# A change to a kernel

A Trainium2 kernel in raw Bass. Each change is traced through the code before it is run; then its result is given, and at the end why.

## The inputs

From the reference program:

~~~python
D_MODEL = 1024
BATCH = 1
SEQ = 1024
DEPTH = 1
HEAD_DIM = 64
POOL_WINDOWS = (2, 4, 8, 16)
POOL_GROUP_DIM = D_MODEL // 16
POOL_DIM = len(POOL_WINDOWS) * POOL_GROUP_DIM
ATTN_GROUPS = ((128, 1), (512, 4), (2048, 16))
N_ATTN_HEADS = (D_MODEL - POOL_DIM) // HEAD_DIM
HEADS_PER_GROUP = N_ATTN_HEADS // len(ATTN_GROUPS)
ATTN_DIM = N_ATTN_HEADS * HEAD_DIM
D_MIX = POOL_DIM + ATTN_DIM
D_IN = POOL_DIM + 3 * ATTN_DIM
D_FF = 64 * int(math.ceil(8 * D_MODEL / (3 * 64)))
RMS_EPS = 1e-6
kernel_name = "hymba_pool_dilated_alibi_macaron"
_drawn_inputs = setup_inputs
def setup_inputs(seed: int = 0) -> dict:
    key = jax.random.key(seed)
    ks = jax.random.split(key, 20)
    f32 = jnp.float32
    def nrm(k, shape, fan_in):
        return jax.random.normal(k, shape, f32) * (fan_in ** -0.5)
    def gain(k, n):
        return 1.0 + 0.02 * jax.random.normal(k, (DEPTH, n), f32)
    return {
        "x": jax.random.normal(ks[0], (BATCH, SEQ, D_MODEL), f32),
        "g_ffn1_pre": gain(ks[1], D_MODEL),
        "w1_gate": nrm(ks[2], (DEPTH, D_MODEL, D_FF), D_MODEL),
        "w1_up": nrm(ks[3], (DEPTH, D_MODEL, D_FF), D_MODEL),
        "w1_down": nrm(ks[4], (DEPTH, D_FF, D_MODEL), D_FF),
        "g_ffn1_post": gain(ks[5], D_MODEL),
        "g_mix_pre": gain(ks[6], D_MODEL),
        "w_in": nrm(ks[7], (DEPTH, D_MODEL, D_IN), D_MODEL),
        "w_pool_lin": nrm(ks[8], (DEPTH, len(POOL_WINDOWS), POOL_GROUP_DIM, POOL_GROUP_DIM), POOL_GROUP_DIM),
        "pool_scale": gain(ks[9], POOL_DIM),
        "w_out": nrm(ks[10], (DEPTH, D_MIX, D_MODEL), D_MIX),
        "g_mix_post": gain(ks[11], D_MODEL),
        "g_ffn2_pre": gain(ks[12], D_MODEL),
        "w2_gate": nrm(ks[13], (DEPTH, D_MODEL, D_FF), D_MODEL),
        "w2_up": nrm(ks[14], (DEPTH, D_MODEL, D_FF), D_MODEL),
        "w2_down": nrm(ks[15], (DEPTH, D_FF, D_MODEL), D_FF),
        "g_ffn2_post": gain(ks[16], D_MODEL),
    }
def setup_inputs(seed=0):
    import zlib
    import numpy as np
    out = dict(_drawn_inputs(seed))
    spreads = {}
    factors = {'g_ffn1_pre': 3.802,
     'g_ffn1_post': 5.631,
     'g_mix_pre': 3.698,
     'pool_scale': 12.003,
     'g_mix_post': 11.96,
     'g_ffn2_pre': 20.5,
     'g_ffn2_post': 36.563}
    for name, (base, spread) in spreads.items():
        noise = np.random.default_rng([zlib.crc32(name.encode()), seed]).standard_normal(out[name].shape)
        drawn = base * np.exp(spread * noise) if base else spread * noise
        out[name] = __import__('jax').numpy.asarray(drawn.astype(out[name].dtype))
    for name, factor in factors.items():
        out[name] = (out[name] * factor).astype(out[name].dtype)
    return out
~~~

## The kernel

This version passes the check below. Parts that the changes do not touch are left out, as marked.

~~~python
from contextlib import ExitStack
import numpy as np
import concourse.bass as bass
from concourse import mybir
F32 = mybir.dt.float32
F32R = mybir.dt.float32r
ALU = mybir.AluOpType
ACT = mybir.ActivationFunctionType
AX = mybir.AxisListType
P = 128
SEQ, D = 1024, 1024
HALF = SEQ // 2
HT = HALF // P
NT = SEQ // P
DT = D // P
FF = 64 * -(-8 * D // (3 * 64))
HEAD = 64
NGROUP, HPG = 3, 4
POOL_DIM = D // 4
POOL_WINDOWS = (2, 4, 8, 16)
DILATION = (1, 4, 16)
# ... lines 22 to 27 stand in the diff
PAD = max(POOL_WINDOWS) // 2
SLOPES = [float(np.float32(2.0 ** (-8.0 * (i + 1) / N_HEADS))) for i in range(N_HEADS)]
STAT_EXP = 7
POOL_STEPS = 1 + 2 * (2 + 4) + 4 * len(POOL_WINDOWS)
GP, PAIRS, PROD, HALF_D = 10, 11, 7, DT // 2
# ... lines 33 to 35 left out
X_T, Y_T, Z_T = range(3)
FIRST_G = [(X_T, 0), (Y_T, 0), (Z_T, 0)], [(Z_T, 1), (X_T, 1), (Y_T, 1)]
# ... lines 38 to 43 left out
TAIL_AT = {(X_T, 0): 0, (Y_T, 0): 1, (Z_T, 0): 2, (Z_T, 1): 7, (X_T, 1): 8, (Y_T, 1): 9}
TAIL_BANK = {(X_T, 0): 7, (Y_T, 0): 6, (Z_T, 0): 7, (Z_T, 1): 1, (X_T, 1): 5, (Y_T, 1): 1}
FIRST_STEPS = M_AT[2, 0]
G_BANK = (0, 1, 2, 3, 0, 1, 3)
OP_A11, OP_A12, OP_S2, OP_S3, OP_S1, OP_A22, OP_S4 = range(7)
OP_A21 = OP_S2
X_OP = (OP_A11, OP_S2, OP_S3, OP_S1, OP_A12, OP_A22, OP_S4)
# ... lines 51 to 60 left out
TURN1_BANK, TURN2_BANK = (6, 0, 2, 4), (2, 0, 2, 6)
# ... lines 62 to 80 left out
LAST_PARTS = [(slice(0, D),)] * (HT - 1) + [(slice(0, HALF), slice(HALF, D))]
RAW_SLOTS = 4
IN_UNITS = (POOL_DIM + 3 * N_HEADS * HEAD) // P
OUT_UNITS = DT
# ... lines 85 to 87 left out
G0, D0 = [_starts[0], _starts[5]], [_starts[1], _starts[6]]
# ... lines 89 to 93 left out
_groups = [2 + 6 * a + 2 * g + e for g in range(NGROUP) for a in range(3) for e in range(2)]
IN_COLS = [_groups + [0, 1], [0, 1] + _groups]
Q_FFN, Q_MIX = (0, 16), 8
R_FFN, R_MIX = (0, 16), 8
# ... lines 98 to 104 stand in the diff
    (7, "mid"): [("step", 1)], (8, "mid"): [("step", 2)],
    (8, "end"): [("v", b) for b in range(0, 4)],
    (9, "mid"): [("between", 0)],
    (9, "end"): [("step", 3)],
# ... lines 109 to 129 left out
TR_NAT, TR_ROWS, TR_END = (10, 21), 22, 36
# ... lines 131 to 152 left out
def layer_program(nc, io, out, xs1, xs2):
    hd = nc.dram_tensor("hd_dram", (PROD, PAIRS, P, HALF), F32).ap()
    ctx = ExitStack()
    with ctx:
# ... lines 157 to 163 left out
        def sem(name):
            return ctx.enter_context(nc.semaphore(name))
# ... lines 166 to 169 left out
        neg_half = sb("neg_half", [P, 1])
        ss1, ms1, r1, ss2, ms2, r2 = (sb(n, [P, NT]) for n in ("ss1", "ms1", "r1", "ss2", "ms2", "r2"))
# ... lines 172 to 176 left out
        raw = sb("raw", [P, RAW_SLOTS, D])
# ... lines 178 to 187 left out
        xg = over(0, "xg", [P, 7, 2, HALF_D, HALF], F32R)
        tail_w = [over(kb, f"tail_w{kb}", [P, 2, D], F32R) for kb in (96, 104, 64)]
        g_post_r = over(72, "g_post_r", [P, D])
        g_pre_r = over(76, "g_pre_r", [P, D])
# ... lines 192 to 204 left out
        y0 = over(112, "y0", [P, HT, D])
# ... lines 206 to 232 left out
        ps = ctx.enter_context(nc.psum_tensor("ps", [P, 8, 512], F32))
# ... lines 234 to 242 left out
        hi_done = sem("hi_done")
        lo_done = sem("lo_done")
# ... lines 245 to 253 left out
        y_act = sem("y_act")
        y_dve = sem("y_dve")
        mix_act = sem("mix_act")
        mix_dve = sem("mix_dve")
        mix_fin = sem("mix_fin")
# ... lines 259 to 264 stand in the diff
        tail_done = sem("tail_done")
        pad_done = sem("pad_done")
        shi_done = sem("shi_done")
        slo_done = sem("slo_done")
        ident_in = sem("ident_in")
# ... lines 270 to 273 left out
        g0_in = sem("g0_in")
# ... lines 275 to 286 left out
        sq2_done = sem("sq2_done")
        ms2_done = sem("ms2_done")
        r2_done = sem("r2_done")
# ... lines 290 to 292 left out
        xlo_done = sem("xlo_done")
# ... lines 294 to 374 left out
        def y_tile(i):
            return y0[:, i, :] if i < HT else y1[:, i - HT, :]
# ... lines 377 to 434 left out
        def _(sp):
# ... lines 436 to 468 left out
            def gate_up(p):
                load_unit(p, 0)
                load_unit(p, 1)
                store_tail(p)
                for n in range(2, UNITS):
                    load_unit(p, n)
                    if n >= 4 and n % 2 == 0:
                        store_h(p, n // 2 - 2)
                store_h(p, GP - 2)
            def load_operand(p, d):
# ... lines 479 to 481 left out
                else:
                    sp.wait_ge(used, G0[p] + G_STEPS - (5 if d < 4 else 4))
                sp.wait_ge(h_out, 16 * PROD * (PAIRS * p + j + 1))
                sp.dma_start(st_op[:, d % ST, 0:HALF], hd[q, j, :, :]).then_inc(st_in[d % ST], 16)
            def load_down(p, b, g):
                j0, j1 = W_GROUPS[g]
                w, cols = io[f"w{p + 1}_down"], slice(b % 2 * HALF, (b % 2 + 1) * HALF)
                if j0 == 0:
                    rows = (P, TAIL)[b // 2]
                    r0 = TAIL0 + b // 2 * P
                    sp.dma_start(wd_block(b, 0)[0:rows, :], w[r0:r0 + rows, cols]).then_inc(wd_in[b][g], 16)
# ... lines 493 to 495 left out
                sp.dma_start(dst, rows[b // 2]).then_inc(wd_in[b][g], 16)
            def down(p):
# ... lines 498 to 500 left out
                sp.wait_ge(used, end - 4)
# ... lines 502 to 505 left out
                sp.wait_ge(used, end - 3)
                for g in (2, 3, 4):
                    load_down(p, B22, g)
                sp.wait_ge(used, end)
# ... lines 510 to 520 left out
            def load_proj(u, dst, src):
                k = u - IN_U0[0]
                sp.wait_ge(lo_done, D0[0] if k < RAW_SLOTS else u - RAW_SLOTS + 1)
                sp.dma_start(dst(raw[:, k % RAW_SLOTS, :]), src).then_inc(p_loaded[k % RAW_SLOTS], 16)
            def project():
                for hf in (0, 1):
                    for l, col in enumerate(IN_COLS[hf]):
                        load_proj(IN_U0[hf] + l, lambda ap: ap.rearrange("p (a f) -> p a f", a=DT),
                                  io["w_in"].rearrange("(a p) f -> p a f", p=P)[:, :, col * P:(col + 1) * P])
                for n in range(3 * OUT_UNITS):
                    l = n % OUT_UNITS
# ... lines 532 to 546 stand in the diff
                load_tail(1, t)
            gate_up(1)
            down(1)
            for n, (i, c) in enumerate((i, c) for i in range(HT) for c in LAST_PARTS[i]):
                sp.wait_ge(last_dve, n + 1)
                sp.dma_start(out[HALF + i * P:HALF + (i + 1) * P, c], y1[:, i, c]).then_inc(last_out, 16)
            sp.wait_ge(last_out, 16 * (NT + 1))
        @block.scalar
        def _(act):
            def hi_tail(p, t):
                if p:
                    act.wait_ge(tr_done, TR_END)
                act.wait_ge(tail_in[t], (16, 16, 32)[t] * (p + 1))
                act.activation(tail_w[t][:, 0, :], raw[:, t, :], ACT.Copy).then_inc(hi_done, 1)
            def hi_g(p, m):
# ... lines 562 to 564 left out
                elif p:
                    act.wait_ge(used, G0[1])
# ... lines 567 to 572 left out
                act.activation(small(m % RING, 0), src, ACT.Copy).then_inc(hi_done, 4 if m == M_FRONT - 1 else 1)
            def hi_d(p, d):
                q, j = divmod(d, PAIRS)
                hi = d_ops(p, d)[0]
                if p and d in (LATE0, LATE0 + 1):
                    act.wait_ge(lo_done, D0[p] + PAIRS * (PROD - 1))
                elif p and d > LATE0:
                    act.wait_ge(used, D0[p] + d - LATE + 1)
                else:
                    act.wait_ge(used, G0[p] + G_STEPS - 4 + 2 * d if d < 3 else D0[p] + d - 2)
# ... lines 583 to 592 left out
                a.then_inc(hi_done, 1)
            def hi_proj(u):
# ... lines 595 to 603 left out
                act.activation(big(out_slot(u), 0), raw[:, k % RAW_SLOTS, :], ACT.Copy)\
                   .then_inc(hi_done if u < OUT_U0 else w_hi_done, 1)
            squares = [0, 0]
            def x_load(r):
# ... lines 608 to 610 left out
                if r in (0, 1):
                    act.wait_ge(lo_done, D0[0])
                if r in (R_MIX, R_MIX + 1):
                    act.wait_ge(pT_done, NTILES)
                if r in (R_FFN[1], R_FFN[1] + 1):
                    act.wait_ge(lo_done, D0[1])
# ... lines 617 to 620 left out
            def x_store(r):
# ... lines 622 to 624 left out
                act.dma_start(dst, y_tile(i)).then_inc(x_out[r % 2] if r < R_FFN[1] else last_out, 16)
            def sq1(r, junk, ready):
# ... lines 627 to 629 left out
                wait(act, sq2_done, squares[0])
                squares[1] = r + 1
                act.activation(junk, y_tile(i), ACT.Square, accum_out=ss1[:, i:i + 1]).then_inc(sq1_done, 1)
# ... lines 633 to 639 left out
            def sq2(q, junk):
                i = q % NT
                if q < NT:
                    act.wait_ge(x0_in[i], 16)
                else:
                    act.wait_ge(xnew_done, q - NT + 1)
# ... lines 646 to 652 stand in the diff
                    act.wait_ge(sq2_done, q - HT + NT)
                for b, dst in enumerate(x_split(q, 0)):
                    a = act.activation(dst, x_turned(bank, b), ACT.Copy)
                a.then_inc(xhi_done, 1)
            def x_copy(q, bank, late=False):
                if late:
# ... lines 659 to 664 stand in the diff
                        act.wait_ge(xlo_done, Q_FFN[p] + HT + i + 1)
                    else:
                        act.wait_ge(s14_done, 2 * (HT * p + i) + (1 if o == OP_S1 else 2))
                    if i == 0 and o != OP_S3:
                        act.wait_ge(used, G0[p] + TAIL_AT[(Z_T, 1) if o == OP_S1 else (Y_T, 1)] + 1)
                    if i == 0 and o == OP_S1:
                        act.wait_ge(tail_done, 4 * p + 2)
                    act.activation(xg[:, o, 0, :, i * P:(i + 1) * P], s_sum(o, i).rearrange("p (a c) -> p a c", a=HALF_D),
                                   ACT.Copy).then_inc(shi_done, 1)
            def silu_tail(p, t, half):
                act.wait_ge(used, G0[p] + TAIL_AT[t, half] + 1)
                src, rows = ps[:, TAIL_BANK[t, half], :], P if t == X_T else TAIL
                if half == 1:
                    act.wait_ge(slo_done, N_S * p + S_NO[OP_S3, 2])
                dst = tail_operand({(X_T, 0): 0, (X_T, 1): 2, (Z_T, 0): 3, (Z_T, 1): 1}[t, half])
                act.activation(dst[0:rows, :], src[0:rows, :], ACT.Silu).then_inc(tail_act, 1)
                if t == Z_T:
                    n = 3 * (2 * p + half) + (3 if half == 0 else 2)
                    if half == 0:
                        act.wait_ge(xn_done, Q_FFN[p] + NT)
                    act.activation(up_rows(half)[TAIL:P, :], src[TAIL:P, :], ACT.Copy).then_inc(tail_act, 1)
                    act.wait_ge(tail_act, n)
                    act.dma_start(up_rows(half)[0:TAIL, :], up_rows(half)[TAIL:P, :]).then_inc(up_in, 16)
            def keep_m1(p, n):
# ... lines 689 to 691 left out
                act.activation(m1b[:, n % 2, :], ps[:, g_bank(n, 0), :], ACT.Copy).then_inc(m1_done, 1)
# ... lines 693 to 744 left out
            def gate_up(p):
                first_steps(p)
                m = len(FIRST_M)
                for n in range(2, UNITS):
                    for k in range(PROD):
                        if m + 5 < M_STEPS:
                            hi_g(p, m + 5)
                        elif m in (M_STEPS - 4, M_STEPS - 2):
                            hi_d(p, (m - M_STEPS + 4) // 2)
                        if k == 0:
                            keep_m1(p, n)
                            if n % 2:
                                silu(p, n - 1, 3)
                        if k == 4 and n % 2 == 0:
                            silu(p, n, 0)
                            silu(p, n, 1)
                        if k == 6 and n % 2 == 0:
                            silu(p, n, 2)
                        m += 1
# ... lines 764 to 812 left out
            def project_in(hf):
                u0 = IN_U0[hf]
                for l in range(IN_UNITS):
# ... lines 816 to 837 left out
                    src, scale = ps[:, 4 * (1 - hf) + l % 2, :], 1.0
# ... lines 839 to 845 left out
                    else:
                        g, a, e = (col - 2) // 2 % 3, (col - 2) // 6, col % 2
                        if a == 0:
                            scale = QK_SCALE
# ... lines 850 to 866 left out
            def items(todo):
                for what, n in todo:
# ... lines 869 to 878 left out
                    elif what == "pool":
                        tt, c, b = n // 2, n % 2, POOL_NO[n]
                        act.wait_ge(tr_done, b + 1)
                        act.activation(mixT[:, tt, c * HALF:(c + 1) * HALF], ps[:, TR_BANK[b], :], ACT.Copy,
                                       scale=pool_scale[:, tt:tt + 1]).then_inc(tr_act, 1)
# ... lines 884 to 909 left out
            def out_x_hi(n):
# ... lines 911 to 916 left out
                act.activation(hs_out[0][:, n % 3, 0:x.shape[-1]], x, ACT.Copy).then_inc(hi_done, 1)
# ... lines 918 to 920 left out
            def evac_mix(part):
                for b, i in enumerate(OUT_TILES[part]):
                    if b < len(OUT_TILES[part]) - 1:
                        act.wait_ge(mix_fin, sum(len(t) - 1 for t in OUT_TILES[:part]) + b + 1)
                    else:
                        act.wait_ge(used, OUT_U0 + OUT_UNITS * (part + 1))
                    act.activation(y_tile(i)[:, 0:HALF], ps[:, 2 * b, :], ACT.Copy).then_inc(mix_act, 1)
            def project_out():
                x_load(R_MIX)
                x_load(R_MIX + 1)
                for n in range(3 * OUT_UNITS - 1):
# ... lines 932 to 937 left out
                    for i in range(HT):
                        if n == OUT_TURN[i]:
                            x_hi(Q_FFN[1] + i, 6)
                            x_copy(Q_FFN[1] + i, 6)
                    for i in range(EARLY):
                        if n == OUT_SQ1[i]:
                            sq1(R_MIX + i, junk_f[:, :], mixed)
                        if n == OUT_SQ2[i]:
                            x_store(R_MIX + i)
                            x_load(R_MIX + i + 2)
                            sq2(Q_FFN[1] + i, junk_f[:, :])
                    if n >= 3 * OUT_UNITS - 3:
                        hi_tail(1, n - 3 * OUT_UNITS + 3)
            def last_mixed():
# ... lines 952 to 954 left out
                hi_tail(1, Z_T)
                for i in range(EARLY, NT - 1):
# ... lines 957 to 959 left out
                    sq2(Q_FFN[1] + i, junk_f[:, :])
            def last_tiles():
                for i in range(HT):
                    act.wait_ge(y_dve, evac_count(DVE_EVAC, 1, PROD - 1, i, 0))
# ... lines 964 to 979 stand in the diff
            x_copy(2, TURN1_BANK[2], late=True)
            sq2(5, junk_0[:, 5, :])
            x_copy(3, TURN1_BANK[3], late=True)
            sq2(6, junk_0[:, 6, :])
            sq2(7, junk_0[:, 7, :])
            hi_tail(0, Z_T)
            gate_up(0)
# ... lines 987 to 993 left out
            gate_up(1)
# ... lines 995 to 997 left out
        def _(dve):
            def lo_tail(p, t):
                dve.wait_ge(hi_done, G0[p] + t + 1)
                dve.tensor_tensor(tail_w[t][:, 1, :], raw[:, t, :], tail_w[t][:, 0, :].bitcast(F32), ALU.subtract)\
                   .then_inc(lo_done, 1)
            def lo_g(p, m):
                n, k = M_ORDER[m]
                dve.wait_ge(hi_done, g_step(p, n, k))
                src = t_tile(n, T_AT[k]) if k in T_AT else w_block(n, {0: B11, 4: B21, 6: B22}[k])
                dve.tensor_tensor(small(m % RING, 1), src, small(m % RING, 0).bitcast(F32), ALU.subtract)\
                   .then_inc(lo_done, 4 if m == M_FRONT - 1 else 1)
            def lo_d(p, d):
                q, j = divmod(d, PAIRS)
                dve.wait_ge(hi_done, D0[p] + d + 1)
# ... lines 1012 to 1018 left out
                a.then_inc(lo_done, 1)
# ... lines 1020 to 1022 left out
            def lo_proj(u):
                dve.wait_ge(hi_done, u + 1)
                w_lo(u).then_inc(lo_done, 1)
# ... lines 1026 to 1037 left out
            def x_norm(q, g_pre):
                i = q % NT
                dst = xn_tile(q // Q_FFN[1], i)
                dve.wait_ge(r2_done, q + 1)
                if q >= NT and not (q >= Q_FFN[1] and i >= 6):
                    x_stored(dve, q - NT)
                dve.scalar_tensor_tensor(out=dst, in0=y_tile(i), scalar=r2[:, i:i + 1], in1=g_pre[:, :], op0=ALU.mult,
                                         op1=ALU.mult).then_inc(xn_done, 1)
            def x_lo(q, bank, copied=False):
                dve.wait_ge(xhi_done, q + 1)
                if copied:
                    dve.wait_ge(xcopy_done, HT * (q // Q_FFN[1]) + q % NT + 1)
                hi = x_split(q, 0)
                for b, dst in enumerate(x_split(q, 1)):
                    a = dve.tensor_tensor(dst, x_turned(bank, b), hi[b].bitcast(F32), ALU.subtract)
                a.then_inc(xlo_done, 1)
# ... lines 1054 to 1171 left out
            def gate_up(p):
                first_steps(p)
                m = len(FIRST_M)
                for n in range(2, UNITS):
                    for k in range(PROD):
                        if m + 4 < M_STEPS:
                            lo_g(p, m + 4)
                        if k == 1:
                            combine(p, n, 1)
                        if k == 2:
                            combine(p, n, 2)
                        if k == 3:
                            combine(p, n, 3)
                        if k == 4 and n % 2:
                            times_up(p, n, 0)
                            times_up(p, n, 1)
                        if m == M_STEPS - 2:
                            lo_d(p, 1)
                        if k == 5:
                            combine(p, n, 4)
                            if n % 2:
                                times_up(p, n, 2)
                        if k == 6:
                            combine(p, n, 5)
                            if n % 2:
                                times_up(p, n, 3)
                        if m == M_STEPS - 3:
                            lo_d(p, 0)
                        m += 1
                dve.wait_ge(u_done, 5 * PAIRS * (p + 1) - 3)
                for x in (6, 7, 8):
                    if x == 8:
                        lo_d(p, 2)
                    a, op, b = U_SUMS[x - 4]
                    dve.wait_ge(h_done, 4 * GP * p + 4 * (GP - 1) + max(a, b) + 1)
                    dve.tensor_tensor(h_operand(x), hst[:, a, :], hst[:, b, :], ALU.add if op == "+" else ALU.subtract)\
                       .then_inc(u_done, 1)
# ... lines 1209 to 1450 left out
            def last_mixed():
# ... lines 1452 to 1460 left out
                x_norm(Q_FFN[1] + 5, g_pre_r)
                x_new(R_MIX + 7)
                x_norm(Q_FFN[1] + 6, g_pre_r)
                x_norm(Q_FFN[1] + 7, g_pre_r)
            def last_tiles():
                dve.wait_ge(x_last_in, 16)
                def finish(i):
# ... lines 1468 to 1470 left out
                    for c in LAST_PARTS[i]:
                        y = y1[:, i, c]
                        dve.scalar_tensor_tensor(out=y, in0=y, scalar=r1[:, HT + i:HT + i + 1], in1=x_last[:, i, c],
                                                 op0=ALU.mult, op1=ALU.add).then_inc(last_dve, 1)
                for i in range(HT):
# ... lines 1476 to 1478 left out
                    y, c = y_at(C22, i), slice(HT + i, HT + i + 1)
                    dve.wait_ge(sq1_done, R_FFN[1] + HT + i + 1)
                    dve.wait_ge(msa_done, i + 1)
                    dve.tensor_scalar(ms1[:, c], ss1[:, c], 4.0 / D, msa[:, i:i + 1], ALU.mult, ALU.add)\
# ... lines 1483 to 1496 stand in the diff
            lo_tail(0, Z_T)
            x_norm(6, g_pre_r)
            x_norm(7, g_pre_r)
            gate_up(0)
# ... lines 1501 to 1507 left out
            gate_up(1)
# ... lines 1509 to 1511 left out
        def _(pool):
            pool.memset(neg_half[:, :], -0.5).then_inc(zeroed, 1)
            pool.wait_ge(zeroed, 1)
            def rstd(ss, ms, r, i, ms_done, n, half):
                f = 4.0 if half else 1.0
                c = slice(i, i + 1)
                pool.tensor_scalar(ms[:, c], ss[:, c], f / D, f * RMS_EPS, ALU.mult, ALU.add).then_inc(ms_done, 1)
                pool.wait_ge(ms_done, n + 1)
                return pool.tensor_tensor(r[:, c], ms[:, c], neg_half[:, :], ALU.pow)
            def scale_of_y(r):
                pool.wait_ge(sq1_done, r + 1)
# ... lines 1523 to 1529 stand in the diff
                if pre_of:
                    pool.dma_start(pre_to[:, :], io[pre_of].to_broadcast([P, D])).then_inc(g_in, 16)
            def t_add(p, n, t):
                if n:
                    pool.wait_ge(lo_done, g_step(p, n - 1, T_USER[t]))
# ... lines 1535 to 1548 left out
            def tail_sums(p):
                for x, (a, op, b) in enumerate(U_SUMS):
# ... lines 1551 to 1555 left out
                    pool.tensor_tensor(tail_operand(4 + x), tail_operand(a), tail_operand(b),
                                       ALU.add if op == "+" else ALU.subtract).then_inc(u_done, 1)
            def h_sums(p, j):
                for x, (a, op, b) in enumerate(U_SUMS[:2] if j == GP - 1 else U_SUMS):
                    pool.wait_ge(h_done, 4 * (GP * p + j) + max(a, b) + 1)
                    pool.tensor_tensor(h_operand(4 + x), hst[:, a, :], hst[:, b, :],
                                       ALU.add if op == "+" else ALU.subtract).then_inc(u_done, 1)
# ... lines 1563 to 1577 left out
            def gate_up(p):
                first_steps(p)
                for n in range(2, UNITS):
                    for t in (0, 2, 1, 3):
                        t_add(p, n, t)
                    if n % 2 == 0:
                        h_sums(p, n // 2 - 1)
                pool.wait_ge(used, G0[p] + G_STEPS - 4)
                pad(p, 3, wd_block(B22, 0), t_done, len(T_LIST) * (p + 1))
                h_sums(p, GP - 1)
                pool.wait_ge(used, G0[p] + G_STEPS - 3)
                pad(p, 4, wd_block(B21, 0), u_done, 5 * PAIRS * (p + 1))
# ... lines 1590 to 1615 left out
            def pooling():
# ... lines 1617 to 1624 left out
                for tt in range(2):
                    src, dst = u_pad[:, tt, :], wins[0][:, :]
                    for lvl in range(2 * tt + 2):
                        w = POOL_WINDOWS[lvl]
                        s = w // 2
                        step(pool.tensor_tensor(dst[:, 0:END - s], src[:, 0:END - s], src[:, s:END], ALU.add))
                        step(pool.tensor_copy(dst[:, END - s:END], src[:, END - s:END]))
                        if lvl >= 2 * tt:
                            rows = slice(lvl % 2 * HEAD, (lvl % 2 + 1) * HEAD)
# ... lines 1634 to 1648 left out
            def pool_weights():
                pool.wait_ge(used, IN_U0[1])
                pool.memset(sel_w[:, :, :], 0.0).then_inc(zeroed, 1)
                pool.wait_ge(zeroed, 2)
# ... lines 1653 to 1659 stand in the diff
            for i in range(HT, NT):
                scale_of_y(R_FFN[0] + i)
                scale_x(Q_MIX + i)
            pool_weights()
# ... lines 1664 to 1670 left out
            for n, at in enumerate((HI_AT, LO_AT_ROW)):
                r = slice(at, at + N_HEADS)
                pool.tensor_copy(spread_w[r, :].rearrange("p (h e) -> p h e", e=HEAD),
                                 ident[r, r].rearrange("p (h o) -> p h o", o=1)
                                 .to_broadcast([N_HEADS, N_HEADS, HEAD])).then_inc(spread_in, 1)
                pool.wait_ge(spread_in, n + 1)
            pool.wait_ge(pv_done, NTILES)
            gains(g_post_r, "g_mix_post", g_pre_r, "g_ffn2_pre")
            for n in POOL_LO:
                u = OUT_U0 + n
                pool.wait_ge(w_hi_done, n + 1)
                pool.tensor_tensor(big(out_slot(u), 1), raw[:, (u - IN_U0[0]) % RAW_SLOTS, :],
# ... lines 1683 to 1699 left out
            for i in range(HT):
                c = slice(HT + i, HT + i + 1)
                pool.wait_ge(ms1_done, R_FFN[1] + HT + i + 1)
                pool.tensor_tensor(r1[:, c], ms1[:, c], neg_half[:, :], ALU.pow).then_inc(r1_done, 1)
        @block.tensor
        def _(pe):
            def turn_x(q, bank):
                pe.wait_ge(xn_done, q + 1)
                i = q % NT
                if q < Q_MIX + HT:
                    if q >= Q_MIX and i >= 2:
                        pe.wait_ge(xlo_done, q - 1)
                elif q != Q_FFN[1]:
                    pe.wait_ge(xlo_done, q)
                src = y_tile(q % NT)
                for a in range(DT):
                    mm = pe.transpose(ps[:, bank + a // 4, a % 4 * P:(a % 4 + 1) * P], src[:, a * P:(a + 1) * P],
                                      ident[:, :])
                mm.then_inc(xT_done, 1)
# ... lines 1719 to 1721 left out
            def turn_second(p, i):
# ... lines 1723 to 1727 left out
                elif i == 2:
                    pe.wait_ge(xlo_done, q - 1)
                elif p == 0:
                    pe.wait_ge(xlo_done, 3 - i)
                    pe.wait_ge(xcopy_done, 3 - i)
# ... lines 1733 to 1736 left out
                for a in range(DT):
                    mm = pe.transpose(ps[:, bank + a // 4, a % 4 * P:(a % 4 + 1) * P], src[:, a * P:(a + 1) * P],
                                      ident[:, :])
                mm.then_inc(xT_done, 1)
            def tail_product(p, t, half):
                s = TAIL_AT[t, half]
                bank = TAIL_BANK[t, half]
                if s == 0:
                    pe.wait_ge(hi_done, G0[p] + 1)
                    pe.wait_ge(xhi_done, Q_FFN[p] + HT)
                elif half == 0:
                    pe.wait_ge(lo_done, G0[p] + t + 1)
                else:
# ... lines 1750 to 1756 stand in the diff
                elif s == 2:
                    pe.wait_ge(tail_act, 6 * p + 1)
                elif s == 9:
                    pe.wait_ge(tail_act, 6 * p + 5)
                acc = ps[:, bank, :]
                hi, lo = (tail_w[t][:, part, :].rearrange("p (a f) -> p a f", a=DT) for part in (0, 1))
                if s == 0:
# ... lines 1764 to 1777 stand in the diff
                    o = ((OP_A11, OP_A12), (OP_A21, OP_A22))[half][a // HALF_D]
                    x_hi, x_lo = xg[:, o, 0, a % HALF_D, :], xg[:, o, 1, a % HALF_D, :]
                    pe.matmul(acc, hi[:, a, :], x_hi, start=(a == 0), stop=False)
                    pe.matmul(acc, hi[:, a, :], x_lo, start=False, stop=False)
                    mm = pe.matmul(acc, lo[:, a, :], x_hi, start=False, stop=(a == DT - 1))
                mm.then_inc(used, 1)
            def product(p, m):
                n, k = M_ORDER[m]
                bank, slot, o = g_bank(n, k), m % RING, X_OP[k]
                pe.wait_ge(lo_done, g_step(p, n, k))
                if n == 0 and o not in (OP_A11, OP_A12, OP_A22):
                    pe.wait_ge(slo_done, N_S * p + S_NO[o, HT - 1])
                if n < 2:
                    if (n, k) == (0, 0):
                        if p == 0:
                            pe.wait_ge(xcopy_done, HT)
# ... lines 1794 to 1813 left out
                hi, lo = small(slot, 0), small(slot, 1)
                acc = ps[:, bank, :]
                more = k in (4, 6)
                for a in range(HALF_D):
                    x_hi, x_lo = xg[:, o, 0, a, :], xg[:, o, 1, a, :]
                    pe.matmul(acc, hi[:, a, :], x_hi, start=(a == 0 and not more), stop=False, skip_group_check=more)
                    pe.matmul(acc, hi[:, a, :], x_lo, start=False, stop=False, skip_group_check=more)
                    mm = pe.matmul(acc, lo[:, a, :], x_hi, start=False, stop=(a == HALF_D - 1), skip_group_check=more)
                mm.then_inc(used, 1)
            def gate_up(p):
                for t, half in FIRST_G[0]:
                    tail_product(p, t, half)
                    if t in TURN2_AFTER:
                        turn_second(p, TURN2_AFTER[t])
                for m in range(M_FRONT):
                    product(p, m)
                    if m + 3 in TURN2_AFTER:
                        turn_second(p, TURN2_AFTER[m + 3])
                for t, half in FIRST_G[1]:
                    tail_product(p, t, half)
                for m in range(M_FRONT, M_STEPS):
                    product(p, m)
            def down(p):
                for d in range(D_STEPS):
# ... lines 1838 to 1854 left out
                    for i in range(HT):
                        if j == 0 and q >= 2:
                            bank_left(p, q, i)
                        mm = tile_product(p, d, i)
# ... lines 1859 to 1867 left out
            def tile_product(p, d, i):
                q, j = divmod(d, PAIRS)
                (hi, lo), top = d_ops(p, d), q in ON_TOP
                acc, at = ps[:, d_bank(q, i), :], slice(i * P, (i + 1) * P)
# ... lines 1872 to 1876 left out
            def last_steps():
# ... lines 1878 to 1881 left out
                for i in range(HT):
                    for d in range(LATE0 + (2 if i < 2 else 0), D_STEPS):
                        if i == 0:
                            pe.wait_ge(lo_done, D0[1] + d + 1)
                        mm = tile_product(1, d, i)
# ... lines 1887 to 1890 left out
            def weights_by_x(u, half, bank, mid=()):
                pe.wait_ge(lo_done, u + 1)
                hi = big(out_slot(u), 0).rearrange("p (a f) -> p a f", a=DT)
                lo = big(out_slot(u), 1).rearrange("p (a f) -> p a f", a=DT)
                for a in range(DT):
                    if a == DT // 2:
                        items(mid)
                    x_hi, x_lo = xe[half][:, 0, a, :], xe[half][:, 1, a, :]
                    pe.matmul(ps[:, bank, :], hi[:, a, :], x_hi, start=(a == 0), stop=False)
                    pe.matmul(ps[:, bank, :], hi[:, a, :], x_lo, start=False, stop=False)
                    mm = pe.matmul(ps[:, bank, :], lo[:, a, :], x_hi, start=False, stop=(a == DT - 1))
# ... lines 1902 to 1922 left out
            def turn_v(v):
# ... lines 1924 to 1932 left out
                for e in range(2):
                    for w in range(2):
                        k0 = (2 * c + e) * P
                        mm = pe.transpose(ps[:, bank, (2 * e + w) * P:(2 * e + w + 1) * P],
# ... lines 1937 to 1950 left out
            def scores(n):
# ... lines 1952 to 1960 left out
                for h in range(HPG):
# ... lines 1962 to 1966 left out
                    mm = pe.matmul(ps[:, s_banks(n) + h % 2, h // 2 * 256:h // 2 * 256 + nk], q[:, T * P:(T + 1) * P],
                                   k_all[r, 2 * g + h // 2, k0:k0 + nk], start=True, stop=True)
                mm.then_inc(s_done, 1)
            def turn(n):
# ... lines 1971 to 1978 left out
                for c in range(len(vs)):
                    for h in range(HPG):
                        mm = pe.transpose(ps[:, 4 + c, h * P:(h + 1) * P], probs[:, n % 2, h, c * P:(c + 1) * P],
                                          ident[:, :])
                mm.then_inc(pT_done, 1)
            def values(n):
# ... lines 1985 to 1995 left out
                for w in (0, 1):
                    for c, v in enumerate(vs):
                        for e in (0, 1):
                            h = 2 * w + e
                            mm = pe.matmul(ps[e * HEAD:(e + 1) * HEAD, 6, w * P:(w + 1) * P], v[:, h * HEAD:(h + 1) * HEAD],
                                           probsT[:, n % 2, c, h * P:(h + 1) * P], start=(c == 0), stop=(c == len(vs) - 1))
                mm.then_inc(pv_done, 1)
            def turn_stat(b):
# ... lines 2004 to 2006 left out
                for T in range(4):
                    n = g * NT + 4 * c + T
                    mm = pe.transpose(ps[0:2 * HPG, bank, T * P:(T + 1) * P],
# ... lines 2010 to 2039 left out
            def turn_back(k):
# ... lines 2041 to 2045 left out
                for j in range(NT):
                    n = j * 2 * HPG
                    mm = pe.transpose(ps[:, bank, n:n + 2 * HPG], rows_[k][:, j * P:(j + 1) * P],
                                      ident[0:2 * HPG, 0:2 * HPG])
                mm.then_inc(tr_done, 1)
            def turn_coefficients():
                pe.wait_ge(coef_done, 2)
                for b in (TR_ROWS, TR_ROWS + 1):
                    bank = tr_bank(b)
                    for T in range(4):
                        mm = pe.transpose(ps[:, bank, T * P:(T + 1) * P], coef[:, 4 * (b - TR_ROWS) + T, :], ident[:, :])
# ... lines 2057 to 2066 left out
            def out_unit(n, only=None):
                part, l = n // OUT_UNITS, n % OUT_UNITS
                u, tiles = OUT_U0 + n, OUT_TILES[part]
                pe.wait_ge(lo_done, u + 1)
                b = out_slot(u)
                for m in only or ((1, 0) if n == 0 else range(len(tiles))):
# ... lines 2073 to 2078 left out
                    hi, lo = (h[:, b, m * P:(m + 1) * P] for h in hs_out)
                    for c in (0, 1):
                        acc, cols = ps[:, 2 * m + c, :], slice(c * HALF, (c + 1) * HALF)
                        pe.matmul(acc, hi, big(b, 0)[:, cols], start=(l == 0), stop=False)
                        pe.matmul(acc, hi, big(b, 1)[:, cols], start=False, stop=False)
                        mm = pe.matmul(acc, lo, big(b, 0)[:, cols], start=False, stop=(l == OUT_UNITS - 1))
                    if l == OUT_UNITS - 1 and m < len(tiles) - 1:
                        mm.then_inc(mix_fin, 1)
                if only != (1,):
                    mm.then_inc(used, 1)
            def project_out():
# ... lines 2090 to 2097 left out
                for n in range(2, 3 * OUT_UNITS):
                    for i in range(HT):
                        if n == OUT_TURN[i]:
                            turn_x(Q_FFN[1] + i, 6)
                    out_unit(n)
                    if 2 <= n < OUT_UNITS - 2:
                        spread_coefficients(n + 2)
            pe.wait_ge(ident_in, 16)
            for i in range(HT):
# ... lines 2107 to 2113 stand in the diff
            project_in()
            project_in_and_attend()
            project_out()
            gate_up(1)
            down(1)
def constants():
# ... lines 2120 to 2126 left out
    for lvl, w in enumerate(POOL_WINDOWS):
        rows, tt = slice(lvl % 2 * HEAD, (lvl % 2 + 1) * HEAD), lvl // 2
# ... lines 2129 to 2134 left out
def kernel(**inputs):
# ... lines 2136 to 2147 left out
    io = {n: nc.dram_tensor(f"in_{n}_dram", a.shape, F32, kind="ExternalInput").ap() for n, a in arrays.items()}
# ... lines 2149 to 2154 left out
~~~

## The check

Each version is built for the chip and then run in the instruction-level simulator with its race detector on. The run must end, and the outputs must be finite and agree with the reference within bounds. A version can fail by a data race, a semaphore race, a deadlock, NaN or inf, wrong values, a read of memory that it has not written, or a refusal by the build. The simulator fills memory that was never written with NaN and refuses most reads of bytes that still belong to an earlier tile.

## Change 1, to the kernel above

~~~diff
--- before.py
+++ after.py
@@ -22,6 +22,7 @@
 N_HEADS = NGROUP * HPG
 SIDE = 64
 RMS_EPS = 1e-6
+MEAN_SCALE = D ** -0.5
 QK_SCALE = HEAD ** -0.5
 MASKED = 1e30
 NTILES = NGROUP * NT
@@ -98,7 +99,7 @@
 OUT_SQ1, OUT_NEW, OUT_SQ2 = (7, 8, 16, 17, 19), (8, 9, 17, 18, 21), (9, 10, 18, 19, 22)
 OUT_NORM, OUT_TURN = (10, 11, 19, 20), (12, 14, 20, 22)
 EARLY = len(OUT_SQ1)
-FILL, FILL_BANK = (6, 0, 8, 3, 14), (5, 5, 5, 5, 6)
+FILL, FILL_BANK = (8, 6, 3, 3, 16), (5, 5, 5, 5, 7)
 STEPS = NTILES + 3
 SCHEDULE = {
     (6, "mid"): [("step", 0)],
@@ -259,6 +260,8 @@
         s3_done = sem("s3_done")
         s14_done = sem("s14_done")
         xcopy_done = sem("xcopy_done")
+        bank7_copied = sem("bank7_copied")
+        eps_done = sem("eps_done")
         tail_in = [sem(f"tail_in{t}") for t in range(3)]
         tail_act = sem("tail_act")
         up_in = sem("up_in")
@@ -532,15 +535,17 @@
                     load_proj(OUT_U0 + n, lambda ap: ap, io["w_out"][l * P:(l + 1) * P, :])
             def load_x0(i):
                 sp.dma_start(y_tile(i), io["x"][i * P:(i + 1) * P, :]).then_inc(x0_in[i], 16)
-            for i in range(HT):
+            load_x0(0)
+            sp.dma_start(g_pre_r[:, :], io["g_ffn1_pre"].to_broadcast([P, D])).then_inc(g0_in, 16)
+            for i in range(1, HT):
                 load_x0(i)
             for t in range(3):
                 load_tail(0, t)
             for i in range(HT, NT):
                 load_x0(i)
+            gate_up(0)
             for ap, name in ((edge[:, :, :], "edge"), (pool_scale[:, :], "pool_scale"), (distance[:, :], "distance")):
                 sp.dma_start(ap, io[name]).then_inc(const_in, 16)
-            gate_up(0)
             down(0)
             project()
             for t in range(3):
@@ -646,7 +651,8 @@
                     act.wait_ge(sq2_done, q)
                     act.wait_ge(sq1_done, squares[1])
                 squares[0] = q + 1
-                act.activation(junk, y_tile(i), ACT.Square, accum_out=ss2[:, i:i + 1]).then_inc(sq2_done, 1)
+                act.activation(junk, y_tile(i), ACT.Square, scale=MEAN_SCALE if q < HT else 1.0,
+                               accum_out=ss2[:, i:i + 1]).then_inc(sq2_done, 1)
             def x_hi(q, bank):
                 act.wait_ge(xT_done, q + 1)
                 if q in (HT, Q_FFN[1] + HT):
@@ -659,6 +665,10 @@
                     act.wait_ge(xlo_done, q + 1)
                 act.activation(y0[:, q % NT, :], ps[:, bank:bank + 2, :].rearrange("p a b -> p (a b)"), ACT.Copy)\
                    .then_inc(xcopy_done, 1)
+            def x_copy_first(half):
+                b = TURN1_BANK[0] + half
+                act.activation(y0[:, 0, half * HALF:(half + 1) * HALF], ps[:, b, :], ACT.Copy)\
+                   .then_inc((xcopy_done, bank7_copied)[half], 1)
             def s_hi(p, o):
                 for i in range(HT):
                     if o in (OP_S2, OP_S3):
@@ -964,16 +974,16 @@
                     act.wait_ge(sq1_done, R_FFN[1] + HT + i)
                     act.activation(junk_d[:, HALF:D], y_at(C22, i), ACT.Square, accum_out=ss1[:, HT + i:HT + i + 1])\
                        .then_inc(sq1_done, 1)
-            act.dma_start(g_pre_r[:, :], io["g_ffn1_pre"].to_broadcast([P, D])).then_inc(g0_in, 16)
             act.dma_start(ident[:, :], io["ident"]).then_inc(ident_in, 16)
             for i in range(HT):
                 sq2(i, junk_0[:, i, :])
             for i in range(HT):
-                if i == 2:
-                    hi_tail(0, X_T)
                 x_hi(i, TURN1_BANK[i])
                 if i == 0:
-                    x_copy(0, TURN1_BANK[0])
+                    x_copy_first(1)
+            act.wait_ge(xlo_done, 1)
+            x_copy_first(0)
+            act.wait_ge(hi_done, G0[0] + 1)
             hi_tail(0, Y_T)
             x_copy(1, TURN1_BANK[1], late=True)
             sq2(4, junk_0[:, 4, :])
@@ -1483,14 +1493,23 @@
                        .then_inc(ms1_done, 1)
                     dve.tensor_tensor(y, y, g_post_b[:, HALF:D], ALU.mult).then_inc(zb_done, 1)
                 finish(HT - 1)
-            dve.wait_ge(g0_in, 16)
+            def add_eps(i):
+                c = slice(i, i + 1)
+                dve.wait_ge(sq2_done, i + 1)
+                dve.tensor_scalar(ms2[:, c], ss2[:, c], RMS_EPS, None, ALU.add).then_inc(eps_done, 1)
+            for i in range(3):
+                add_eps(i)
+                if i == 0:
+                    dve.wait_ge(g0_in, 16)
+                if i == 2:
+                    dve.wait_ge(r2_done, 3)
+                    add_eps(3)
+                x_norm(i, g_pre_r)
+            x_norm(3, g_pre_r)
+            dve.wait_ge(bank7_copied, 1)
             for i in range(HT):
-                x_norm(i, g_pre_r)
-            x_lo(0, TURN1_BANK[0], copied=True)
-            x_lo(1, TURN1_BANK[1])
+                x_lo(i, TURN1_BANK[i])
             lo_tail(0, X_T)
-            x_lo(2, TURN1_BANK[2])
-            x_lo(3, TURN1_BANK[3])
             lo_tail(0, Y_T)
             x_norm(4, g_pre_r)
             x_norm(5, g_pre_r)
@@ -1523,7 +1542,7 @@
                 rstd(ss1, ms1, r1, r % NT, ms1_done, r, not R_MIX <= r < R_FFN[1]).then_inc(r1_done, 1)
             def scale_x(q):
                 pool.wait_ge(sq2_done, q + 1)
-                rstd(ss2, ms2, r2, q % NT, ms2_done, q, False).then_inc(r2_done, 1)
+                rstd(ss2, ms2, r2, q % NT, ms2_done, q - HT, False).then_inc(r2_done, 1)
             def gains(post_to, post_of, pre_to=None, pre_of=None):
                 if post_of:
                     pool.dma_start(post_to[:, :], io[post_of].to_broadcast([P, D])).then_inc(g_in, 16)
@@ -1653,7 +1672,12 @@
                 for n in range(len(POOL_WINDOWS)):
                     a = (n % 2) * HEAD
                     pool.dma_start(sel_w[a:a + HEAD, n // 2, a:a + HEAD], io["w_pool_lin"][n]).then_inc(w_pool_in, 16)
-            for i in range(NT):
+            for i in range(HT):
+                pool.wait_ge(eps_done, i + 1)
+                pool.tensor_tensor(r2[:, i:i + 1], ms2[:, i:i + 1], neg_half[:, :], ALU.pow).then_inc(r2_done, 1)
+            pool.wait_ge(tail_in[X_T], 16)
+            pool.tensor_copy(tail_w[X_T][:, 0, :], raw[:, X_T, :]).then_inc(hi_done, 1)
+            for i in range(HT, NT):
                 scale_x(i)
             gate_up(0)
             down(0)
@@ -1750,7 +1774,7 @@
                     pe.wait_ge(xlo_done, Q_FFN[p] + NT)
                 if s < 2:
                     if p == 0:
-                        pe.wait_ge(xcopy_done, 1)
+                        pe.wait_ge((bank7_copied, xcopy_done)[s], 1)
                     else:
                         pe.wait_ge(xlo_done, Q_FFN[1] + HT)
                         pe.wait_ge(xcopy_done, 2 * HT)
@@ -1764,14 +1788,14 @@
                     for a in range(DT):
                         x_hi = xg[:, (OP_A11, OP_A12)[a // HALF_D], 0, a % HALF_D, :]
                         pe.matmul(acc, hi[:, a, :], x_hi, start=(a == 0), stop=False)
-                    pe.wait_ge(lo_done, G0[p] + 1)
-                    for a in range(DT):
-                        x_hi = xg[:, (OP_A11, OP_A12)[a // HALF_D], 0, a % HALF_D, :]
-                        pe.matmul(acc, lo[:, a, :], x_hi, start=False, stop=False)
-                    pe.wait_ge(xlo_done, Q_FFN[p] + HT)
-                    for a in range(DT):
-                        x_lo = xg[:, (OP_A11, OP_A12)[a // HALF_D], 1, a % HALF_D, :]
-                        mm = pe.matmul(acc, hi[:, a, :], x_lo, start=False, stop=(a == DT - 1))
+                    for part in ((1, 0), (0, 1))[p]:
+                        if part == 0:
+                            pe.wait_ge(lo_done, G0[p] + 1)
+                        else:
+                            pe.wait_ge(xlo_done, Q_FFN[p] + HT)
+                        for a in range(DT):
+                            x = xg[:, (OP_A11, OP_A12)[a // HALF_D], part, a % HALF_D, :]
+                            mm = pe.matmul(acc, (lo, hi)[part][:, a, :], x, start=False, stop=(part == p and a == DT - 1))
                     mm.then_inc(used, 1)
                     return
                 for a in range(DT):
@@ -2107,7 +2131,7 @@
                 fill(i)
                 turn_x(i, TURN1_BANK[i])
             pe.wait_ge(xlo_done, 1)
-            pe.wait_ge(xcopy_done, 1)
+            pe.wait_ge(bank7_copied, 1)
             fill(HT)
             gate_up(0)
             down(0)
~~~

### Trace

1. Inventory, in diff order.
   - `MEAN_SCALE` is added.
   - `FILL` and `FILL_BANK` change; the last fill moves from bank 6 to bank 7.
   - Semaphores `bank7_copied` and `eps_done` are added.
   - SP issues the `g_pre_r` load after `load_x0(0)`, and the three constant loads after `gate_up(0)`.
   - `sq2` gets a scale for q < 4.
   - `x_copy_first` splits the tile 0 copy over banks 6 and 7 into `y0[:, 0, :]`.
   - The ACT prologue loses the gain DMA and `hi_tail(0, X_T)`.
   - DVE gets `add_eps` (`ss2` to `ms2`) and a reordered prologue.
   - Pool shifts the `ms2_done` threshold by 4, computes `r2` columns 0 to 3 and writes `tail_w[X_T]` hi.
   - PE changes waits in `tail_product`, its accumulation order, and the wait before `fill(HT)`.

2. Mean scaling. `D ** -0.5` is 1/32, so Square(x/32) accumulated over 1024 columns is the mean square. `add_eps` adds `RMS_EPS` alone, and Pool raises it to -0.5. For q = 4 to 7 and later the scale is 1.0, and `scale_x` still multiplies by 1/D. The condition `q < HT` excludes q = 8 and 16. The values agree.

3. Does the `ms2_done` threshold still name its own increment? The first `scale_x` is q = 4: n = 0, and the wait is for 1 after one increment. At q = 7 it is 4 after 4; at q = 23 it is 20 after 20. `add_eps` increments `eps_done` only. Any other waiter on `ms2_done` would be in lines left out. The printed counts match.

4. The `r2` handshake. DVE: `add_eps(0)` needs `sq2_done` 1, then `g0_in` 16, then `x_norm(0)` needs `r2_done` 1. Pool waits for `eps_done` 1 and gives it. `add_eps(1)` and `x_norm(1)` follow alike. At i = 2 DVE issues `add_eps(2)` (eps 3), waits for `r2_done` 3, which Pool reaches from eps 3, then `add_eps(3)` (eps 4). `x_norm(3)` needs `r2_done` 4. Pool has nothing before these that needs DVE. Each column of `ms2` is written once by DVE and read by Pool behind `eps_done`; Pool's next write of those columns, at q = 8, comes after these waits. No cycle exists. `neg_half` is covered by the wait on `zeroed`.

5. The gain load. `g_pre_r` lies at 76 to 80 KiB. Its DMA still gives `g0_in` 16, and DVE waits on it before `x_norm(0)`. The previous DMA was also issued at the start with no wait in front, so the position gains no writer before it. The constant DMAs come after `gate_up(0)` on SP; the users shown, such as `pool_scale` in `items`, run in attention. A use inside `gate_up(0)` is not printed. That ordering rests on `const_in` waits in omitted lines.

6. Pool's copy into `tail_w[X_T]` hi, 96 to 100 KiB. Could ACT's junk squares still be writing there? Pool passes `eps_done` 4, which follows `sq2_done` 4, so squares 0 to 3 are complete. Squares 4 to 7 ran after the old `hi_tail` on ACT and already had to avoid these live bytes. The source `raw[:, 0, :]` is covered by `tail_in[X_T]` 16. The operands are SBUF, legal for GpSimd, and the output is F32R. `lo_tail` subtracts whatever hi was stored, so a rounding difference is absorbed.

7. Can `hi_done` be met by the wrong increment? The waits of `lo_tail(0, X_T)` and PE want G0[0]+1. ACT could otherwise increment first through `hi_tail(0, Y_T)`, but `act.wait_ge(hi_done, G0[0] + 1)` stands directly before it. `x_hi` increments `xhi_done`, not this one. Hence Pool's increment is first on every schedule.

8. Banks 6 and 7 during the prologue. `turn_x(0, 6)` fills both. ACT runs `x_hi(0)`, then `x_copy_first(1)` on bank 7, giving `bank7_copied` 1. DVE waits for that before `x_lo(0)` reads banks 6 and 7. ACT meanwhile handles `x_hi(1..3)` on banks 0 to 5. ACT then waits for `xlo_done` 1 before `x_copy_first(0)` reads bank 6, so DVE has left it. DVE is by then on banks 0 and 1 or later, whose `x_hi` was awaited by `xhi_done`. The Trainium skill on PSUM says two engines reading one bank and quadrant collide; none of these pairs does. `x_copy(1..3, late=True)` wait for their own `xlo_done`.

9. PE against those reads. `fill(0..3)` use bank 5; `turn_x(3, 4)` writes it only after the last of them. `fill(HT)` now targets bank 7 behind `xlo_done` 1 and `bank7_copied` 1, so `x_hi(0)`, the copy and `x_lo(0)` are finished, while ACT may still read bank 6. That is a different bank. The body of `fill` is omitted; its operands cannot be traced.

10. The first tail products. `(X_T, 0)` goes to bank 7 with `(bank7_copied, xcopy_done)[0]`; `(Y_T, 0)` goes to bank 6 with `xcopy_done` 1, which is given only by the bank 6 copy. `(Z_T, 0)` returns to bank 7 behind `tail_act` 1. The total of `xcopy_done` in the prologue stays 4, so `turn_second` at i = 0 (wants 3, banks 2 and 3) and i = 1 (wants 2, banks 0 and 1) keep their meaning.

11. Does `xcopy_done` 1 also cover the right half of `y0[:, 0, :]`? Its increment follows ACT's wait for `xlo_done` 1, which follows DVE's wait for `bank7_copied`. The right half is therefore ordered. PE's transpose of tile 0 finished before `x_hi(0)`, so overwriting the tile is safe too.

12. Accumulation in `tail_product`, s = 0. At p = 0 the parts are (1, 0): hi by x_lo after `xlo_done` 4, then lo by x_hi after `lo_done` 1. Stop falls at part 0 == p, a = 7, the last matmul. At p = 1 the parts are (0, 1), and stop falls at part 1, a = 7. Both orders form the same three products.

13. Cycle check over the prologue. DVE needs `bank7_copied`, which needs only `turn_x(0)`. ACT needs `xlo_done` 1 and Pool's copy. Pool needs `eps_done` 4 and an SP load. DVE's `lo_tail(0, X_T)` needs Pool's copy, and `lo_tail(0, Y_T)` needs ACT. PE's `turn_x(i)` needs `xn_done`, from DVE norms placed before every `x_lo`. The graph has an order.

14. Forecast. The riskiest new access is ACT's read of bank 6 in `x_copy_first(0)` beside DVE and the PE fill; `act.wait_ge(xlo_done, 1)` and the fill's move to bank 7 close it. Pool's share in `hi_done` is closed by ACT's wait. What remains is the omitted `fill` body and `const_in` waits. The change is expected to pass.

Verdict before the run: it passes the check (chance of passing: 87 in 100).

### Result

The version passed the check. It also gave the right result on a Trainium2 chip.

## Why change 1 passed

A near version was refused by the build:

~~~text
AssertionError: tensor_scalar on nc.gpsimd: op0=add and op1=pow must each be one of bypass, add, subtract, mult, max, min, is_equal, is_gt, is_ge, is_le, is_lt, the Pool engine's TENSOR_SCALAR op set (neuron-cc: NCC_IXCG966 "Instruction engine check failed (Pool)"; a bit-vector op pair is a Vector-engine-only form there, NCC_IBIR766). not_equal and the bit-vector ops run on nc.vector.tensor_scalar; divide, pow, mod and abs_max on neither engine's tensor_scalar
  line 2164, in kernel: layer_program(nc, io, out, xs1, xs2)
  line 1518, in layer_program: @block.gpsimd
  line 1665, in _: pool.tensor_scalar(r2[:, i:i + 1], ss2[:, i:i + 1], RMS_EPS, -0.5, ALU.add, ALU.pow).then_inc(r2_done, 1)
~~~

From that version to this one:

~~~diff
--- before.py
+++ after.py
@@ -262,4 +262,5 @@
         xcopy_done = sem("xcopy_done")
         bank7_copied = sem("bank7_copied")
+        eps_done = sem("eps_done")
         tail_in = [sem(f"tail_in{t}") for t in range(3)]
         tail_act = sem("tail_act")
@@ -979,6 +980,7 @@
             for i in range(HT):
                 x_hi(i, TURN1_BANK[i])
-                if i == 1:
+                if i == 0:
                     x_copy_first(1)
+            act.wait_ge(xlo_done, 1)
             x_copy_first(0)
             act.wait_ge(hi_done, G0[0] + 1)
@@ -1492,8 +1494,18 @@
                     dve.tensor_tensor(y, y, g_post_b[:, HALF:D], ALU.mult).then_inc(zb_done, 1)
                 finish(HT - 1)
-            for i in range(HT):
+            def add_eps(i):
+                c = slice(i, i + 1)
+                dve.wait_ge(sq2_done, i + 1)
+                dve.tensor_scalar(ms2[:, c], ss2[:, c], RMS_EPS, None, ALU.add).then_inc(eps_done, 1)
+            for i in range(3):
+                add_eps(i)
                 if i == 0:
                     dve.wait_ge(g0_in, 16)
+                if i == 2:
+                    dve.wait_ge(r2_done, 3)
+                    add_eps(3)
                 x_norm(i, g_pre_r)
+            x_norm(3, g_pre_r)
+            dve.wait_ge(bank7_copied, 1)
             for i in range(HT):
                 x_lo(i, TURN1_BANK[i])
@@ -1662,6 +1674,6 @@
                     pool.dma_start(sel_w[a:a + HEAD, n // 2, a:a + HEAD], io["w_pool_lin"][n]).then_inc(w_pool_in, 16)
             for i in range(HT):
-                pool.wait_ge(sq2_done, i + 1)
-                pool.tensor_scalar(r2[:, i:i + 1], ss2[:, i:i + 1], RMS_EPS, -0.5, ALU.add, ALU.pow).then_inc(r2_done, 1)
+                pool.wait_ge(eps_done, i + 1)
+                pool.tensor_tensor(r2[:, i:i + 1], ms2[:, i:i + 1], neg_half[:, :], ALU.pow).then_inc(r2_done, 1)
             pool.wait_ge(tail_in[X_T], 16)
             pool.tensor_copy(tail_w[X_T][:, 0, :], raw[:, X_T, :]).then_inc(hi_done, 1)
~~~

The easiest place to break was the new rsqrt path for tiles 0 to 3. The near version put both operations into one Pool instruction: `pool.tensor_scalar(r2[:, i:i + 1], ss2[:, i:i + 1], RMS_EPS, -0.5, ALU.add, ALU.pow)`. The build refused it. By its message, each operation of a `tensor_scalar` on `nc.gpsimd` must come from a fixed list. `add` is in that list and `pow` is not; the message also bars `pow` from the Vector engine's `tensor_scalar`. The rule comes from the message, not from a skill page.

This version splits the work. DVE runs `dve.tensor_scalar(ms2[:, c], ss2[:, c], RMS_EPS, None, ALU.add)`, and Pool runs `pool.tensor_tensor(r2[:, i:i + 1], ms2[:, i:i + 1], neg_half[:, :], ALU.pow)`. The second is the form that `rstd` already used in the passing kernel.

The split adds one handoff, from DVE to Pool; the one back, through `r2_done`, was already there, and only DVE's explicit wait for `r2_done` 3 is new in it. `pool.wait_ge(eps_done, i + 1)` orders Pool's read of `ms2` after DVE's write. `x_norm` waits for `r2_done` at q + 1. DVE's wait for `r2_done` 3 follows `add_eps(0)` to `add_eps(2)`, which give Pool the three increments it needs, so no cycle forms. The near version gave no program, so its timing and values were not run. The diff also moves `x_copy_first(1)` and adds the waits for `xlo_done` and `bank7_copied`; the message says nothing of these.

The trace in hindsight. Step 4 decided it: its counts for `eps_done` and `r2_done` hold on recount. It never asked whether Pool accepts `pow`, the question on which the near version failed; only the message shows that.

Step 13 is false in "which needs only `turn_x(0)`": ACT's queue also puts `sq2` 0 to 3, with their `x0_in` waits, and `x_hi(0)` before `x_copy_first(1)`. These add no cycle.

Step 5 rested on left-out `const_in` waits, step 6 on junk buffers not printed, and step 9 on the omitted body of `fill`. The simulator pass settles these for the checker; the separate chip run gave the right result.

To carry over. When a change fuses or splits arithmetic on Pool, check each ALU operation against the set that the particular instruction form accepts there. Then count the handoff semaphores in both directions if the work is split across engines.
